# A change to a kernel

A Trainium2 kernel in Tile. Each change is traced through the code before it is run; then its result is given, and at the end why.

## The inputs

From the reference program:

~~~python
D_MODEL = 1024
BATCH = 1
SEQ = 256
DEPTH = 1
D_RNN = 1024
RNN_BLOCKS = 16
RNN_BW = D_RNN // RNN_BLOCKS
CONV_W = 4
LRU_C = 8.0
N_HEADS = 16
N_KV = 4
HEAD_DIM = 64
GROUP = N_HEADS // N_KV
WINDOW = 128
BLOCK_Q = 128
Q_DIM = N_HEADS * HEAD_DIM
KV_DIM = N_KV * HEAD_DIM
N_EXPERTS = 32
TOP_K = 4
D_FF = 1024
SWIGLU_LIMIT = 7.0
SWIGLU_ALPHA = 1.702
MOE_BLOCK = 128
EPS = 1e-6
SPLITS = (D_RNN, D_RNN, Q_DIM, KV_DIM, KV_DIM, D_MODEL, D_MODEL)
D_IN = sum(SPLITS)
kernel_name = "hybrid_rglru_swa_sink_moe_block"
_drawn_inputs = setup_inputs
def setup_inputs(seed: int = 0) -> dict:
    key = jax.random.key(seed)
    ks = jax.random.split(key, 24)
    f32 = jnp.float32
    L = DEPTH
    def nrm(k, shape, scale):
        return jax.random.normal(k, shape, f32) * scale
    def gain(k, shape):
        return 1.0 + 0.05 * jax.random.normal(k, shape, f32)
    u = jax.random.uniform(ks[12], (L, D_RNN), f32, 0.9, 0.999)
    sig = u ** (1.0 / LRU_C)
    rg_lambda = jnp.log(sig) - jnp.log1p(-sig)
    return {
        "x": nrm(ks[0], (BATCH, SEQ, D_MODEL), 1.0),
        "c": nrm(ks[1], (BATCH, D_MODEL), 1.0),
        "w_ada": nrm(ks[2], (L, D_MODEL, 6 * D_MODEL), 0.5 * D_MODEL ** -0.5),
        "b_ada": nrm(ks[3], (L, 6 * D_MODEL), 0.02),
        "norm_pre_mix": gain(ks[4], (L, D_MODEL)),
        "norm_post_mix": gain(ks[5], (L, D_MODEL)),
        "norm_pre_ffn": gain(ks[6], (L, D_MODEL)),
        "norm_post_ffn": gain(ks[7], (L, D_MODEL)),
        "w_in": nrm(ks[8], (L, D_MODEL, D_IN), D_MODEL ** -0.5),
        "b_in": nrm(ks[9], (L, D_IN), 0.02),
        "conv_w": nrm(ks[10], (L, CONV_W, D_RNN), CONV_W ** -0.5),
        "conv_b": nrm(ks[11], (L, D_RNN), 0.02),
        "rg_w_a": nrm(ks[13], (L, RNN_BLOCKS, RNN_BW, RNN_BW), RNN_BW ** -0.5),
        "rg_b_a": nrm(ks[14], (L, D_RNN), 0.02),
        "rg_w_x": nrm(ks[15], (L, RNN_BLOCKS, RNN_BW, RNN_BW), RNN_BW ** -0.5),
        "rg_b_x": nrm(ks[16], (L, D_RNN), 0.02),
        "rg_lambda": rg_lambda,
        "attn_sinks": nrm(ks[17], (L, N_HEADS), 0.5),
        "w_o_rnn": nrm(ks[18], (L, D_RNN, D_MODEL), D_RNN ** -0.5),
        "w_o_attn": nrm(ks[19], (L, Q_DIM, D_MODEL), Q_DIM ** -0.5),
        "w_out": nrm(ks[20], (L, D_MODEL, D_MODEL), D_MODEL ** -0.5),
        "router_w": nrm(ks[21], (L, D_MODEL, N_EXPERTS), D_MODEL ** -0.5),
        "router_b": nrm(ks[22], (L, N_EXPERTS), 0.01),
        "moe_w1": nrm(jax.random.fold_in(ks[23], 0), (L, N_EXPERTS, D_MODEL, 2 * D_FF), D_MODEL ** -0.5),
        "moe_b1": nrm(jax.random.fold_in(ks[23], 1), (L, N_EXPERTS, 2 * D_FF), 0.02),
        "moe_w2": nrm(jax.random.fold_in(ks[23], 2), (L, N_EXPERTS, D_FF, D_MODEL), D_FF ** -0.5),
        "moe_b2": nrm(jax.random.fold_in(ks[23], 3), (L, N_EXPERTS, D_MODEL), 0.02),
    }
def setup_inputs(seed=0):
    import zlib
    import numpy as np
    out = dict(_drawn_inputs(seed))
    spreads = {}
    factors = {'norm_post_ffn': 4.123,
     'rg_b_a': 8.0,
     'rg_b_x': 8.0,
     'attn_sinks': 4.331,
     'router_b': 3.359,
     'moe_b1': 8.0,
     'moe_b2': 8.0}
    for name, (base, spread) in spreads.items():
        noise = np.random.default_rng([zlib.crc32(name.encode()), seed]).standard_normal(out[name].shape)
        drawn = base * np.exp(spread * noise) if base else spread * noise
        out[name] = __import__('jax').numpy.asarray(drawn.astype(out[name].dtype))
    for name, factor in factors.items():
        out[name] = (out[name] * factor).astype(out[name].dtype)
    return out
~~~

## The kernel

This version passes the check below. Parts that the changes do not touch are left out, as marked.

~~~python
import math
from contextlib import ExitStack
import concourse.bass as bass
import concourse.tile as tile
from concourse import mybir
from concourse._compat import with_exitstack
F32 = mybir.dt.float32
F32R = mybir.dt.float32r
I32 = mybir.dt.int32
AF = mybir.ActivationFunctionType
OP = mybir.AluOpType
AX = mybir.AxisListType
ENG = mybir.EngineType
P = 128
D = 1024
S = 256
KC = D // P
NH = 16
# ... lines 19 to 24 stand in the diff
RING = 18
WARM = 5
KW = (2, 2, 1)
NEG = -1.0e30
PLAN = {0: ('', 'g0 s1'), 1: ('', 'h0 c1 s0 c0'), 2: ('A', 'g1 m1 A'), 3: ('R1 A M00 m0', 'h1 A R0 X00'), 4: ('d1 M01', 's3 X01'), 5: ('d0 M02', 'X02 E00 D0 A M10 A'), 6: ('', 'M11 N00 X10 M12'), 7: ('E01 s2 X11 N01', 'X12 T000 A'), 8: ('P00 T010', 'E10 c2 A T011'), 9: ('P01 m2', 'N10 c3 E11'), 10: ('', 'N11 D1 g3 q0 q1 S0 T100'), 11: ('P10 A T110', 'R2 T111 g2 m3'), 12: ('R3 P11', 'h2 A'), 13: ('S1', 'h3 d2 D2 d3 D3 A'), 14: ('', 'q2 S2 q3 y0 S3'), 15: ('A y2', ''), 16: ('y1', 'A'), 17: ('', 'A y3'), 19: ('', 'A A')}
ISSUE = {-1: 'wwaww', 0: 'aw', 2: 'w', 5: 'a', 8: 'aw', 11: 'w', 14: 'aa', 19: 'aw', 21: 'w', 22: 'aw', 28: 'w', 29: 'w', 31: 'w', 33: 'a', 36: 'aa', 37: 'aw', 42: 'w', 43: 'wawwa', 49: 'w', 50: 'w', 52: 'awa', 54: 'w', 60: 'w', 64: 'e', 69: 'ww', 71: 'e', 72: 'e', 74: 'e', 76: 'eee'}
BIG = 3.0e38
VEC = {}
_o = 0
for _n, _w in (("b_ada", 48), ("n_pre_mix", 8), ("n_post_mix", 8), ("n_pre_ffn", 8), ("n_post_ffn", 8),
               ("b_xr", 8), ("b_gr", 8), ("b_q", 8), ("b_k", 2), ("b_ga_r", 8), ("b_ga_a", 8),
               ("cw0", 8), ("cw1", 8), ("cw2", 8), ("cw3", 8), ("cb", 8), ("rba", 8), ("rbx", 8), ("lam", 8)):
# ... lines 37 to 42 left out
def tile_hybrid_block(ctx: ExitStack, tc: tile.TileContext, x_in, c, vecs, rows, w_ada, w_g1, w_qk, w_v, w_gate,
                      w_bd, w_or, w_oa, w_o, w_router, w1, b1, w2, b2, out):
    nc = tc.nc
    consts = ctx.enter_context(tc.tile_pool(name="consts", bufs=1))
    big = ctx.enter_context(tc.tile_pool(name="big", bufs=1))
    ring = ctx.enter_context(tc.tile_pool(name="ring", bufs=RING))
    sm = ctx.enter_context(tc.tile_pool(name="sm", bufs=2))
    psum = ctx.enter_context(tc.tile_pool(name="psum", bufs=1, space=bass.MemoryType.PSUM))
    before_experts = ExitStack()
    tmp = before_experts.enter_context(tc.tile_pool(name="tmp", bufs=5))
    ctx.enter_context(tc.manual_schedule())
    def wtile(src, shape, queue=nc.sync):
        t = ring.tile([P] + list(shape), F32, name="w", tag="w")
        queue.dma_start(out=t, in_=src)
        return t
    def rtile(shape, name):
        return ring.tile([P] + list(shape), F32, name=name, tag="w")
    def t2(shape=(512,), parts=P, name="t2"):
        return tmp.tile([parts] + list(shape), F32, name=name, tag="t2")
    def bank(tag, shape=(512,), parts=P):
        return psum.tile([parts] + list(shape), F32, name="bank_" + tag, tag=tag, bufs={"p": 3, "a": 5}[tag])
    x = big.tile([P, 2, D], F32, name="x", tag="x")
    cs = rtile((2, D), "cs")
    cb, sc_ = cs[:, 0], cs[:, 1]
    nc.sync.dma_start(out=cb, in_=bass.AP(tensor=c.tensor, offset=c.offset, ap=[[0, P], [1, D]]))
    for t in range(2):
        nc.sync.dma_start(out=x[:, t], in_=x_in[:, t])
    wada = [ring.tile([P, 2, D], F32, name="w", tag="w")]
    for n in range(2):
        nc.sync.dma_start(out=wada[0][:, n], in_=w_ada[0, :, n])
    vec = tmp.tile([P, NVEC], F32, name="vec", bufs=1)
    nc.scalar.dma_start(out=vec, in_=vecs)
    def v(name, j=None):
        o, w = VEC[name]
        return vec[:, o:o + w] if j is None else vec[:, o + j:o + j + 1]
    small = consts.tile([P, 8], F32, name="small")
# ... lines 79 to 82 left out
    b = bank("p")
# ... lines 84 to 86 left out
    nc.gpsimd.iota(diff, pattern=[[1, P]], base=0, channel_multiplier=-1, allow_small_or_imprecise_dtypes=True)
    ident = consts.tile([P, P], F32, name="ident")
    nc.vector.tensor_scalar(ident, diff, 0.0, None, op0=OP.is_equal)
    iota = consts.tile([P, S], F32, name="iota")
    nc.gpsimd.iota(iota, pattern=[[1, S]], base=0, channel_multiplier=0, allow_small_or_imprecise_dtypes=True)
    nd = t2((P + S,), name="nd")
    nd0, nd1 = nd[:, :P], nd[:, P:]
    nc.gpsimd.iota(nd0, pattern=[[1, P]], base=0, channel_multiplier=-1, allow_small_or_imprecise_dtypes=True)
    nc.gpsimd.affine_select(out=nd0, in_=nd0, pattern=[[-1, P]], compare_op=OP.is_ge, fill=NEG, base=0,
                            channel_multiplier=1)
    nc.gpsimd.iota(nd1, pattern=[[1, S]], base=-P, channel_multiplier=-1, allow_small_or_imprecise_dtypes=True)
    nc.gpsimd.affine_select(out=nd1, in_=nd1, pattern=[[-1, S]], compare_op=OP.is_ge, fill=NEG, base=P,
                            channel_multiplier=1)
    nc.gpsimd.affine_select(out=nd1, in_=nd1, pattern=[[1, S]], compare_op=OP.is_ge, fill=NEG, base=-1,
                            channel_multiplier=-1)
# ... lines 102 to 104 left out
    lt = consts.tile([P, 4, 8], F32, name="lt")
    ada = consts.tile([P, 48], F32, name="ada")
    junk = rtile((2, D), "junk")
    nc.scalar.activation(junk[:, 0], x[:, 0], AF.Square, accum_out=ssq[:, 0:1])
    nc.vector.scalar_tensor_tensor(junk[:, 1], x[:, 1], 1.0, x[:, 1], op0=OP.mult, op1=OP.mult,
                                   accum_out=ssq[:, 1:2])
    def ada_dot(wt, n, j):
        nc.vector.scalar_tensor_tensor(wt[:, n], wt[:, n], 1.0, sc_, op0=OP.mult, op1=OP.mult,
                                       accum_out=ada[:, j:j + 1])
    rt = sm.tile([P, 2], F32, name="rs")
    nc.scalar.activation(rt, ssq, AF.Sqrt, bias=eps, scale=1.0 / D)
    nc.vector.reciprocal(rt, rt)
    xn = rtile((2, D), "xn")
# ... lines 118 to 121 left out
    for i in range(4):
        b = bank("a", (2, S))
# ... lines 124 to 130 left out
    scb = consts.tile([P, KC], F32, name="scb")
# ... lines 132 to 135 left out
    am = consts.tile([P, 2, KC], F32, name="am")
    xr = big.tile([P, KC, S + 3], F32, name="xr", tag="A")
    nc.vector.memset(xr[:, :, 0:3], 0.0)
    def split(w, pool=True, mid=lambda: None):
        hi, lo = [ring.tile([P, 2 * D], F32R, name=n_, tag="w") for n_ in ("hi", "lo")]
        parts = []
        for h in range(2):
            c_ = slice(h * D, (h + 1) * D)
# ... lines 144 to 146 left out
            (nc.gpsimd if h and pool else nc.vector).tensor_tensor(lo[:, c_], w[:, c_], hi[:, c_], op=OP.subtract)
            parts.append((hi[:, c_], lo[:, c_]))
        return parts
    THREE = ((0, 0), (0, 1), (1, 0))
    def mm3(o, w, z, start, stop, **kw):
        for i, (m, n) in enumerate(THREE):
            nc.tensor.matmul(o, w[m], z[n], start=start and i == 0, stop=stop and i == 2, **kw)
    hTh = big.tile([P, KC, S], F32R, name="hTh", tag="h")
    hTl = ring.tile([P, KC, S], F32R, name="hTl", tag="w")
    def split_h(k):
        nc.scalar.activation(hTh[:, k], hT[k], AF.Copy)
        nc.vector.tensor_tensor(hTl[:, k], hT[k], hTh[:, k], op=OP.subtract)
# ... lines 159 to 172 left out
    g1b = [bank("p") for _ in range(3)] + [bank("a") for _ in range(5)]
# ... lines 174 to 176 left out
    for k in range(KC):
        if k:
            wada.append(rtile((2, D), "w"))
# ... lines 180 to 184 left out
        for h in range(2):
            nc.sync.dma_start(out=wt[:, h * D:(h + 1) * D], in_=w_g1[k, :, h * D:(h + 1) * D])
# ... lines 187 to 193 left out
        if k < PLAIN:
            for f in range(16):
                nc.tensor.matmul(g1(f), wt[:, f * P:(f + 1) * P], hT[k], start=k == 0 and f % 2 == 0, stop=False,
                                 skip_group_check=True)
        else:
            whl = split(wt, mid=lambda: split_h(k))
            for h in range(2):
                for i, (m, n) in enumerate(THREE):
                    for f in range(8):
                        nc.tensor.matmul(g1(8 * h + f), whl[h][m][:, f * P:(f + 1) * P], (hTh, hTl)[n][:, k], start=False,
                                         stop=k == KC - 1 and i == 2, skip_group_check=True)
        if 4 <= k < 4 + PLAIN:
            split_h(k - 4)
    gr = big.tile([P, KC, S], F32, name="gr", tag="gr")
    qT = big.tile([P, KC, S], F32, name="qT", tag="q")
    kT = big.tile([P, 2, S], F32, name="kT", tag="k")
    vv = big.tile([P, 2, S], F32, name="vv", tag="v")
# ... lines 211 to 213 left out
    def mm_pair(w, z, mid, late=False):
        b = bank("p", (2, S))
        turns = [(n, i, k) for n in range(2) for i in range(3) for k in range(KC)]
        if late:
            turns.sort(key=lambda t: t[2])
        for j, (n, i, k) in enumerate(turns):
# ... lines 220 to 222 left out
            nc.tensor.matmul(b[:, n], w[n][m][:, k * P:(k + 1) * P], z[l][:, k],
                             start=k == 0 and i == 0 and (n == 0 or not late), stop=k == KC - 1 and i == 2,
                             skip_group_check=True)
        return b
    def mm_v(w, z, mid):
        mid()
        b = bank("p", (2, S))
# ... lines 230 to 234 left out
    def ev_k(b):
        for n in range(2):
            nc.scalar.activation(kT[:, n], b[:, n], AF.Identity, bias=v("b_k", n))
# ... lines 238 to 244 left out
    def ev_gate(i, b):
        if i % 4 == 0:
            mgate[i // 4] = big.tile([P, KC, S], F32, name="mgate", tag="A" if i >= 4 else "sgr")
        for n in range(2):
            f = 2 * (i % 4) + n
            nc.scalar.activation(mgate[i // 4][:, f], b[:, n], AF.Tanh, scale=0.5,
                                 bias=v("b_ga_r" if i >= 4 else "b_ga_a", f))
# ... lines 252 to 333 left out
    def att_mm(pr, st):
        blk, gs = STEPS[st]
        n = P * (blk + 1)
        bb = [bank("a", (len(gs), n)) for _ in range(2)]
# ... lines 338 to 367 left out
    def att_exp(pr, half):
        if half == 0:
            nc.scalar.activation(ess[pr], ess[pr], AF.Exp)
        for blk, gs in STEPS:
            t = att_tile(pr, half, blk, gs[0])
            for i, g in enumerate(gs):
                h = half * 4 + g
                nc.scalar.activation(t[:, i], t[:, i], AF.Exp, bias=nms[pr][:, blk, h:h + 1],
                                     accum_out=dens[pr][:, blk, h:h + 1])
# ... lines 377 to 398 left out
    def att_apply(pr, blk):
# ... lines 400 to 405 left out
        if not ya:
            ya.append(big.tile([P, KC, S], F32R, name="ya", tag="q"))
            ya.append(ring.tile([P, KC, S], F32R, name="ya", tag="w"))
# ... lines 409 to 414 left out
    order = [(E // 2 + i) % E for i in range(E)]
    w_in_, whl, w1_first = {}, {}, []
# ... lines 417 to 419 left out
    def issue(point):
        for kind in ISSUE.get(point, ""):
# ... lines 422 to 426 left out
            else:
                m = len(w_in_)
                w_in_[m] = wtile(W[m], (2048,))
# ... lines 430 to 445 left out
    row = tmp.tile([P, NROW], F32, name="row", bufs=1)
    nc.sync.dma_start(out=cb, in_=w_bd)
    nc.sync.dma_start(out=row, in_=bass.AP(tensor=rows.tensor, offset=rows.offset, ap=[[0, P], [1, NROW]]))
    rw = tmp.tile([P, KC, E], F32, name="rw", bufs=1)
# ... lines 450 to 452 left out
    for f in range(8):
        b_ = g1b[f // 2][:, (f % 2) * S:(f % 2 + 1) * S]
        nc.scalar.activation(xr[:, f, 3:], b_, AF.Identity, bias=v("b_xr", f))
    bks = {}
    def run(tasks):
        for task in tasks.split():
# ... lines 459 to 461 left out
            elif kind == "m":
                bks[task] = rnn_mm(*n)
            elif kind == "R":
                rnn_gates(*n, bks.pop("m" + task[1:]))
            elif kind == "M":
                bks[task] = att_mm(*n)
            elif kind == "X":
                att_max(*n, bks.pop("M" + task[1:]))
            elif kind == "T":
                att_turn(n[0], n[1], n[2:])
            else:
                {"s": conv_start, "c": conv, "g": gelu, "h": gelu2, "d": decay, "D": decay2, "q": mult_sqrt, "S": scan,
# ... lines 474 to 478 left out
    def merge_r(i, b):
        if not mgp:
            mgp.extend(big.tile([P, KC, S], F32R, name="mgp", tag=tag) for tag in ("sgr", "gr"))
# ... lines 482 to 486 left out
        nc.vector.tensor_tensor(mgp[1][:, c_], mg[:, c_], mgp[0][:, c_], op=OP.subtract)
# ... lines 488 to 490 left out
    for i in range(22):
        if i == 14:
            mg = big.tile([P, KC, S], F32, name="mg", tag="h")
        mid, after = PLAN.get(i, ("", ""))
# ... lines 495 to 501 left out
    gm, a2, gf, sh2 = ada[:, 16:24], ada[:, 32:40], ada[:, 40:48], ada[:, 24:32]
# ... lines 503 to 505 left out
    def spread(dst, col):
        for i in range(2):
            b = bank("p")
            for n in range(4):
                k = 4 * i + n
                nc.tensor.transpose(b[:, n * P:(n + 1) * P], col[:, k:k + 1].to_broadcast([P, P]), ident)
            nc.scalar.activation(dst(i), b, AF.Copy)
    rws = big.tile([P, 2, D], F32, name="rws", tag="h")
    b2s = [big.tile([E, 512], F32, name="b2s", tag=tag) for tag in ("k", "v")]
    for i in range(2):
        nc.scalar.dma_start(out=b2s[i], in_=b2[:, i * 512:(i + 1) * 512])
    b1t, b1r = [t2() for _ in range(2)], consts.tile([P, 2, 512], F32R, name="b1r")
# ... lines 518 to 520 left out
    sel = consts.tile([P, 64], F32R, name="sel")
    nc.vector.tensor_tensor(sel, ident[:, 0:64], ident[:, 64:128], op=OP.add)
    sel2 = consts.tile([64, E], F32R, name="sel2")
    nc.vector.tensor_tensor(sel2, ident[:64, 0:E], ident[:64, E:2 * E], op=OP.add)
    slot = consts.tile([P, 2], F32, name="slot")
    nc.gpsimd.iota(slot[:, 0:1], pattern=[[0, 1]], base=0, channel_multiplier=1, allow_small_or_imprecise_dtypes=True)
    nc.vector.tensor_scalar(slot[:, 1:2], slot[:, 0:1], float(CAP), -float(CAP), op0=OP.is_ge, op1=OP.mult)
    nc.vector.tensor_tensor(slot[:, 0:1], slot[:, 0:1], slot[:, 1:2], op=OP.add)
    for h in range(2):
        nc.scalar.activation(b1r[:, h], b1t[h], AF.Copy)
        nc.vector.tensor_tensor(b1r[64:, h], b1t[h][64:], b1r[64:, h], op=OP.subtract)
    counts_ = t2((2, P), name="before")
    before, ones = counts_[:, 0], counts_[:, 1]
    nc.gpsimd.iota(before, pattern=[[1, P]], base=0, channel_multiplier=-1, allow_small_or_imprecise_dtypes=True)
    nc.vector.tensor_scalar(before, before, 0.0, None, op0=OP.is_gt)
    nc.vector.memset(ones, 1.0)
    ht = rtile((2, D), "ht")
    h2T = big.tile([P, 2, KC, P], F32, name="h2T", tag="A")
    lg = consts.tile([P, 2, E + 4], F32, name="lg")
    nc.gpsimd.memset(lg[:, :, E:], -BIG)
    top = consts.tile([P, 2, 8], F32, name="top")
    mk = consts.tile([P, 2, E + 4], F32, name="mk")
    gate = consts.tile([P, 2, E], F32, name="gate")
    gslot = consts.tile([P, 4], F32, name="gslot")
    mask = consts.tile([P, 2, E], F32, name="mask")
    pos = consts.tile([P, 2, E], F32, name="pos")
    sums = consts.tile([P, 2, 4], F32, name="sums")
    mixb = {(t, h): bank("a") for t in range(2) for h in range(2)}
# ... lines 549 to 556 left out
    def square(src, t, i):
        j = t2()
        nc.scalar.activation(j, src, AF.Square, accum_out=sums[:, t, i:i + 1])
    def first_half(t, i, e=EPS):
        part = sm.tile([P, 1], F32, name="part")
        nc.vector.tensor_scalar(part, sums[:, t, i:i + 1], 1.0 / D, e, op0=OP.mult, op1=OP.add)
        return part
    def rstd2(t, i, part=None):
        part = first_half(t, i) if part is None else part
        r = sm.tile([P, 1], F32, name="rs2")
        nc.scalar.activation(r, sums[:, t, i + 1:i + 2], AF.Sqrt, bias=part, scale=1.0 / D)
# ... lines 568 to 593 left out
    def turn_h2(t):
        for h in range(2):
            b = bank("p", (4, P))
# ... lines 597 to 602 left out
    def shifts():
        b = bank("p", (E,))
        for k in range(KC):
            nc.tensor.matmul(b, sh2[:, k:k + 1].to_broadcast([P, P]), rw[:, k], start=k == 0, stop=k == KC - 1)
        nc.vector.tensor_tensor(row[:, 272:304], row[:, 272:304], b, op=OP.add)
    def logits(t):
        lb = bank("p", (E,))
# ... lines 610 to 612 left out
    def choose(t, lb):
        nc.vector.tensor_tensor(lg[:, t, :E], lb, row[:, 272:304], op=OP.add)
        nc.vector.max(out=top[:, t], in_=lg[:, t, :E])
        nc.vector.memset(top[:, t, 4:8], -BIG)
        nc.vector.match_replace(out=mk[:, t], in_to_replace=top[:, t], in_values=lg[:, t], imm_value=BIG)
        nc.vector.tensor_scalar(mask[:, t], mk[:, t, :E], 1.0e38, None, op0=OP.is_ge)
    def number(t):
        pb = bank("p", (E,))
# ... lines 621 to 623 left out
        nc.vector.scalar_tensor_tensor(pos[:, t], pb, 1.0, mask[:, t], op0=OP.add, op1=OP.mult)
        nc.vector.tensor_scalar(pos[:, t], pos[:, t], -1.0, None, op0=OP.add)
    def weigh():
        nc.vector.tensor_scalar(nv, top[:, :, 0], -1.0, None, op0=OP.mult)
        for t in range(2):
            nc.scalar.activation(gate[:, t], lg[:, t, :E], AF.Exp, bias=nv[:, t:t + 1])
        for t in range(2):
            nc.vector.scalar_tensor_tensor(gate[:, t], gate[:, t], 1.0, mask[:, t], op0=OP.mult, op1=OP.mult,
                                           accum_out=den_g[:, t:t + 1])
        nc.vector.reciprocal(den_g, den_g)
        for t in range(2):
            nc.vector.tensor_scalar(gate[:, t], gate[:, t], den_g[:, t:t + 1], None, op0=OP.mult)
    xgs = {}
    hts = []
    def split_tokens():
        hth = big.tile([P, 2, D], F32R, name="hth", tag="q")
        htl = ring.tile([P, 2, D], F32R, name="htl", tag="w")
        for t in range(2):
            nc.scalar.activation(hth[:, t], ht[:, t], AF.Copy)
            nc.gpsimd.tensor_tensor(htl[:, t], ht[:, t], hth[:, t], op=OP.subtract)
# ... lines 644 to 650 stand in the diff
            for t in range(2):
                slots(b, t, pms[:, t])
            xgs[b] = (big.tile([P, KC, 4, CAP], F32, name="xg", tag="A" if b % 2 else "gr"), pms)
        xg, pms = xgs[b]
        if ps is None:
            ps = bank("p", (2, 4 * CAP))
        for n in range(2):
            f = 2 * i + n
            parts = hts or [ht]
            for t in ts:
                for j, z in enumerate(parts):
                    nc.tensor.matmul(ps[:, n], z[:, t, f * P:(f + 1) * P], pms[:, t].rearrange("p a b -> p (a b)"),
                                     start=t == 0 and n == 0 if len(ts) == 1 else t == 0 and j == 0,
                                     stop=t == 1 and j == len(parts) - 1, skip_group_check=len(ts) == 1)
        if ts[-1] == 1:
            for n in range(2):
# ... lines 667 to 672 stand in the diff
            for t in range(2):
                w_out(t, range(2 * i - 44, 2 * i - 42))
        if i == 22:
            shifts()
            spread(lambda i: rws[:, 0, halves(i)], gm)
        if i == 23:
            spread(lambda i: rws[:, 1, halves(i)], a2)
            nc.scalar.activation(warm, eps, AF.Sqrt)
    def keep_warm(n):
        for _ in range(n):
            nc.tensor.matmul(warm_b, ident, rws[:, 0, halves(0)], start=True, stop=True)
    b0 = order[0] // 4
    pm0 = t2((2, 4, CAP))
# ... lines 686 to 690 left out
    warm_b = bank("a")
# ... lines 692 to 696 left out
    slots(b0, 0, pm0[:, 0])
    xgs[b0] = (None, pm0)
# ... lines 699 to 701 left out
    pss = [gather(b0, i, (0,), bank("a", (2, 4 * CAP))) for i in range(2)]
    choose(1, lb)
    number(1)
    pss += [gather(b0, i, (0,), bank("a", (2, 4 * CAP))) for i in range(2, 4)]
    slots(b0, 1, pm0[:, 1])
    xgs[b0] = (big.tile([P, KC, 4, CAP], F32, name="xg", tag="A" if b0 % 2 else "gr"), pm0)
    gather(b0, 0, (1,), pss[0])
    nb = bank("p", (E,))
    for t in range(2):
        nc.tensor.matmul(nb, ones, mask[:, t], start=t == 0, stop=t == 1)
    cnt = consts.tile([P, E], F32, name="cnt")
    nc.vector.tensor_copy(cnt, nb)
# ... lines 714 to 719 stand in the diff
        rank = t3("ys", (n,))
# ... lines 721 to 726 stand in the diff
        nc.vector.max(out=jobs[:, 8:16], in_=rank)
        nc.vector.tensor_scalar(job_e, jobs, -1.0, float(n), op0=OP.mult, op1=OP.add)
        nc.vector.tensor_scalar(job_s, job_e, float(E), None, op0=OP.is_ge)
        nc.vector.tensor_scalar(job_4e, job_e, float(2 * E), None, op0=OP.is_ge)
        nc.vector.tensor_tensor(job_s, job_s, job_4e, op=OP.add)
        nc.vector.scalar_tensor_tensor(job_e, job_s, -float(E), job_e, op0=OP.mult, op1=OP.add)
        nc.vector.tensor_scalar(job_e, job_e, float(E - 1), None, op0=OP.min)
        nc.vector.tensor_scalar(job_s, job_s, 1.0, float(CAP), op0=OP.add, op1=OP.mult)
        nc.vector.tensor_scalar(job_4e, job_e, 4.0, None, op0=OP.mult)
        nc.vector.tensor_copy(job_i[:, 0], jobs[0:1])
        nc.vector.tensor_copy(job_i[:, 1], job_e[0:1])
    before_experts.close()
    tmp2 = ctx.enter_context(tc.tile_pool(name="tmp2", bufs=1))
    def t3(tag, shape=(512,), dtype=F32):
# ... lines 741 to 749 stand in the diff
            if k == KC - 1:
                for i, o in enumerate(bb):
                    hs = bias(i)
                    for j, (m, z) in enumerate(hs):
                        nc.tensor.matmul(o, m.rearrange("p a b -> p (a b)"), z, start=False, stop=False)
            for i, o in enumerate(bb):
                for q in range(2):
                    c0 = i * D + q * 512
                    nc.tensor.matmul(o[q * CAP:(q + 1) * CAP], xk(k), w1t[k][:, c0:c0 + 512], start=k == 0,
# ... lines 759 to 768 stand in the diff
        nc.vector.scalar_tensor_tensor(li, li, 1.0, gl, op0=OP.add, op1=OP.mult)
        nc.vector.tensor_tensor(li, li, s, op=OP.mult)
        return li
    def turned(li):
        n = li.shape[-1] // P
        ps = bank("p", (n, P))
        for j in range(n):
            nc.tensor.transpose(ps[:, j], li[:, j * P:(j + 1) * P], ident)
        return ps
    def turn(li, aT):
        nc.scalar.activation(aT, turned(li), AF.Copy)
    def second(aT, w2t, ks=range(KC), y=None):
        y = y or bank("a")
        for k in ks:
            for q in range(2):
                nc.tensor.matmul(y[q * CAP:(q + 1) * CAP], aT[:, k % 4, k // 4 * CAP:(k // 4 + 1) * CAP],
                                 w2t[k // 2][:, k % 2, q * 512:(q + 1) * 512], start=k == 0, stop=k == KC - 1)
        return y
    def gated(y, G):
        hi, lo = [tmp2.tile([P, 512], F32R, name="ys", tag=tag, bufs=1) for tag in ("ys", "gl")]
        nc.scalar.activation(hi, y, AF.Copy, scale=G[1])
        nc.vector.scalar_tensor_tensor(lo, y, G[1], hi, op0=OP.mult, op1=OP.subtract)
        return hi, lo
    def combine(G, ys, ts=range(2)):
        for t in ts:
            b = [bank("p") for _ in range(2)]
            for i in (1, 0):
                for q in range(2):
                    qs = slice(q * CAP, (q + 1) * CAP)
                    nc.tensor.matmul(b[q], G[0][qs, t * P:(t + 1) * P], ys[i][qs], start=i == 1, stop=i == 0)
            for q in range(2):
                d = ff[:, t, halves(q)]
                nc.vector.tensor_tensor(d, d, b[q], op=OP.add)
    bt = consts.tile([64, 2, S], F32R, name="bt")
    def rows_turned():
        ps = bank("p", (2, S), 64)
        for i, z in enumerate((pos, gate)):
            for t in range(2):
                z2 = t3("gl", (2, E))
                nc.vector.tensor_copy(z2, z[:, t, None, :].to_broadcast([P, 2, E]))
                nc.tensor.transpose(ps[:, i, t * P:(t + 1) * P], z2.rearrange("p a b -> p (a b)"), ident)
        gT = t3("pm", (S,))
        nc.vector.tensor_copy(gT[:E], ps[:E, 1])
        nc.scalar.activation(bt, ps, AF.Copy)
        nc.vector.tensor_tensor(bt[E:, 1], ps[E:, 1], bt[E:, 1], op=OP.subtract)
        nc.vector.tensor_scalar(bt[E:, 0], ps[E:, 0], 0.0, None, op0=OP.mult)
        return gT
    def spots0(row_of, i=0, G=None, first_slot=None):
        ps = bank("p", (2, S))
        nc.tensor.matmul(ps, row_of.to_broadcast([64, P]), bt, start=True, stop=True)
        if G is None:
            G = tmp2.tile([P, S], F32R, name="G", tag="G", bufs=1)
        g = gslot[:, i:i + 1]
        if first_slot is None:
            nc.vector.tensor_scalar(G, ps[:, 0], slot[:, 0:1], None, op0=OP.is_equal)
        else:
            nc.vector.tensor_scalar(G, ps[:, 0], first_slot, slot[:, 0:1], op0=OP.subtract, op1=OP.is_equal)
        nc.vector.scalar_tensor_tensor(t3("pg", (S,)), G, 1.0, ps[:, 1], op0=OP.mult, op1=OP.mult,
                                       accum_out=g)
        return G, g
    def bias2(gT):
        for t in range(2):
            for h in range(2):
# ... lines 832 to 853 stand in the diff
    w1ts[e] = w1_load(e)
    bb = None
    xk = lambda e: lambda k: xgs[e // 4][0][:, k, e % 4]
    gather(b0, 1, (1,), pss[1])
    b1_ = bias1(e)
    bb = first(xk(e), w1ts[e], b1_, range(0, 2))
    gather(b0, 2, (1,), pss[2])
    bb = first(xk(e), w1ts[e], b1_, range(2, 4), bb)
    gather(b0, 3, (1,), pss[3])
    bb = first(xk(e), w1ts[e], b1_, range(4, 8), bb)
    weigh()
    act[e] = swiglu(bb)
    rest = lambda: None
    for n in range(1, E - 1):
        p_, e = order[n - 1], order[n]
# ... lines 869 to 877 stand in the diff
            bb = first(xk(e), w1ts[e], b1_, range(1, 4), bb)
            tail = rtile((2048,), "tail")
# ... lines 880 to 904 stand in the diff
    w1ts[e], w2ts[p_], w2ts[e] = w1_load(e), w2_load(p_), w2_load(e)
    b1_ = bias1(e)
    bb = first(xk(e), w1ts[e], b1_, range(0, 1))
# ... lines 908 to 924 stand in the diff
        w1t, w2t = job_w, [t_.rearrange("p (a f) -> p a f", a=2) for t_ in job_w[:4]]
        for k in range(KC):
            nc.gpsimd.dma_start(out=w1t[k], in_=w1[bass.ds(e, 1), k].rearrange("o p f -> (o p) f"))
        eq, at = t3("pg", (E,)), sm.tile([P, 2], F32, name="at")
        nc.vector.tensor_scalar(eq, iota[:, :E], job_e[:, j:j + 1], None, op0=OP.is_equal)
        for t in range(2):
# ... lines 931 to 952 stand in the diff
        aT = t3("aT", (4, P))
        turn(swiglu(bb), aT)
        G = spots0(row_of, first_slot=job_s[:, j:j + 1])
        combine(G, gated(second(aT, w2t, y=job_b[2]), G))
    def left(j):
        return nc.values_load(job_i[:, 0, j:j + 1], engines=working, min_val=0, max_val=3 * E,
                              skip_runtime_bounds_check_because="the rank of a pair")
    with tc.If(left(0) > 0):
        job(0)
        for j in range(1, JOBS):
            with tc.If(left(j) > 0):
                job(j)
    act[e] = swiglu(bb)
    nc.scalar.activation(warm, eps, AF.Sqrt)
    y = second(aT_p, w2ts[p_], range(0, 2), bank("p"))
    aT_e = t3("aT", (4, P))
    turn(act[e], aT_e)
    y = second(aT_p, w2ts[p_], range(2, 4), y)
    fb = {(t, h): bank("a") for t in range(2) for h in range(2)}
    for (t, h), b in fb.items():
        nc.tensor.matmul(b, ident, ff[:, t, halves(h)], start=True, stop=False, skip_group_check=True)
    def combine_last(G, ys, stop):
        for i, t, h in ((0, 0, 0), (0, 0, 1), (0, 1, 0), (1, 0, 0), (1, 0, 1), (0, 1, 1), (1, 1, 0), (1, 1, 1)):
            qs = slice(h * CAP, (h + 1) * CAP)
            nc.tensor.matmul(fb[t, h], G[0][qs, t * P:(t + 1) * P], ys[i][qs], start=False, stop=stop and i == 1,
                             skip_group_check=True)
    ys = gated(second(aT_p, w2ts[p_], range(4, 8), y), Gs[0])
    y = second(aT_e, w2ts[e], range(0, 2), bank("p"))
    combine_last(Gs[0], ys, False)
    combine_last(Gs[1], gated(second(aT_e, w2ts[e], range(2, 8), y), Gs[1]), True)
    os, junk = [rtile((2, 2, 512), n_) for n_ in ("os", "junk")]
    def out_square(t, h):
        nc.scalar.activation(junk[:, t, h], fb[t, h], AF.Square, accum_out=sums[:, t, h:h + 1])
# ... lines 986 to 1011 left out
def kernel(**inputs):
# ... lines 1013 to 1024 left out
    cut = np.cumsum([0, D, D, D, 256, 256, D, D])
# ... lines 1026 to 1028 left out
    def pairs(w):
        n = w.shape[1] // 256
        return w.reshape(KC, P, n, 2, P).transpose(2, 1, 3, 0, 4)
    ada_order = [j for k in range(8) for j in (k, 8 + k)] + list(range(16, 48))
    w_ada = a["w_ada"].T.reshape(48, P, D)[ada_order].reshape(24, 2, P, D).transpose(0, 2, 1, 3)
# ... lines 1034 to 1038 left out
    bd = np.stack([a[n].reshape(KC, 2, 64, 64).transpose(1, 2, 0, 3).reshape(P, KC, 64)
                   for n in ("rg_w_a", "rg_w_x")], axis=1).reshape(P, D)
    apart = lambda z: np.concatenate([z[..., 0::2], z[..., 1::2]], axis=-1)
    arrays = {
        "x": a["x"].reshape(2, P, D).transpose(1, 0, 2),
# ... lines 1044 to 1054 left out
        "w_o": a["w_out"].reshape(4, 2, P, D).transpose(0, 2, 1, 3).reshape(4, P, 2 * D),
        "w_router": a["router_w"].reshape(KC, P, E).transpose(1, 0, 2),
        "w1": apart(a["moe_w1"]).reshape(E, KC, P, 2 * D),
        "b1": apart(a["moe_b1"]).reshape(4 * E, 512),
        "w2": a["moe_w2"].reshape(E, 4, 2, P, D).transpose(0, 1, 3, 2, 4),
# ... lines 1060 to 1063 left out
    args = [nc.dram_tensor(k, z.shape, F32, kind="ExternalInput").ap() for k, z in arrays.items()]
    args.append(nc.dram_tensor("out_0_dram", (S, D), F32, kind="ExternalOutput").ap())
# ... lines 1066 to 1069 left out
~~~

## The check

Each version is built for the chip and then run in the instruction-level simulator with its race detector on. The run must end, and the outputs must be finite and agree with the reference within bounds. A version can fail by a data race, a semaphore race, a deadlock, NaN or inf, wrong values, a read of memory that it has not written, or a refusal by the build. The simulator fills memory that was never written with NaN and refuses most reads of bytes that still belong to an earlier tile. Tile gives a tile its slot at its first write; tiles of one tag take their slots in the order in which the code first writes them, while other ready work may be reordered; a deadlock over slots is found when the kernel is built.

## Change 1, to the kernel above

~~~diff
--- before.py
+++ after.py
@@ -19,6 +19,7 @@
 E = 32
 CAP = 64
 JOBS = 15
+WIDE = 20
 EPS = 1e-6
 LIMIT = 7.0
 ALPHA = 1.702
@@ -644,7 +645,7 @@
         hts.extend((hth, htl))
     def slots(b, t, out):
         nc.vector.tensor_tensor(out, iota[:, None, 0:CAP].to_broadcast([P, 4, CAP]),
-                                pos[:, t, 4 * b:4 * b + 4, None].to_broadcast([P, 4, CAP]), op=OP.is_equal)
+                                (pos if b == b0 else posw)[:, t, 4 * b:4 * b + 4, None].to_broadcast([P, 4, CAP]), op=OP.is_equal)
     def gather(b, i, ts=range(2), ps=None):
         if b not in xgs:
             pms = t3("pm", (2, 4, CAP), F32R)
@@ -667,6 +668,20 @@
                 f = 2 * i + n
                 nc.scalar.activation(xg[:, f].rearrange("p e s -> p (e s)"), ps[:, n], AF.Identity, bias=sh2[:, f:f + 1])
         return ps
+    def gather_by(at, xg, tag):
+        pms = t3(tag, (2, CAP), F32R)
+        for t in range(2):
+            nc.vector.tensor_scalar(pms[:, t], iota[:, :CAP], at[:, t:t + 1], None, op0=OP.is_equal)
+        ps = bank("p", (KC, CAP))
+        turns = [(f, t, z_) for f in range(KC) for t in range(2) for z_ in hts]
+        for i, (f, t, z_) in enumerate(turns):
+            nc.tensor.matmul(ps[:, f], z_[:, t, f * P:(f + 1) * P], pms[:, t], start=i == 0, stop=i == len(turns) - 1,
+                             skip_group_check=True)
+        nc.vector.tensor_tensor(xg, ps, sh2[:, :, None].to_broadcast([P, KC, CAP]), op=OP.add)
+    def gather_more(e, xg):
+        at = sm.tile([P, 2], F32, name="at")
+        nc.vector.tensor_scalar(at, posw[:, :, e], float(CAP), None, op0=OP.subtract)
+        gather_by(at, xg, "pm")
     for i in range(22, 26):
         step(i, None)
         if i < 24:
@@ -714,6 +729,35 @@
     jobs = consts.tile([P, 16], F32, name="jobs")
     job_e, job_4e, job_s = [consts.tile([P, 16], F32, name=n_) for n_ in ("job_e", "job_4e", "job_s")]
     job_i = consts.tile([1, 2, 16], I32, name="job_i")
+    swap = consts.tile([P, 4, E], F32, name="swap")
+    z, not_wide, tab, tab4 = [swap[:, i] for i in range(4)]
+    tab_i = consts.tile([1, E], I32, name="tab_i")
+    by = consts.tile([P, 4], F32, name="by")
+    posw = consts.tile([P, 2, E], F32, name="posw")
+    sel2w = consts.tile([64, E], F32R, name="sel2w")
+    over = consts.tile([P, 1], F32, name="over")
+    nc.vector.memset(over, float(CAP))
+    def swap_wide():
+        key, junk = t3("gl", (E,)), t3("ys", (E,))
+        w = order[WIDE]
+        nc.vector.scalar_tensor_tensor(key, cnt, float(E), iota[:, :E], op0=OP.mult, op1=OP.subtract)
+        nc.vector.memset(key[:, 4 * b0:4 * b0 + 4], -BIG)
+        nc.vector.max(out=top[:, 0], in_=key)
+        nc.vector.tensor_scalar(z, key, top[:, 0, 0:1], None, op0=OP.is_equal)
+        nc.vector.tensor_scalar(not_wide, z, -1.0, 1.0, op0=OP.mult, op1=OP.add)
+        nc.vector.tensor_scalar(z[:, w:w + 1], z[:, w:w + 1], -1.0, None, op0=OP.add)
+        def dot(a, b, out):
+            nc.vector.scalar_tensor_tensor(junk[:a.shape[0]], a, 1.0, b, op0=OP.mult, op1=OP.mult, accum_out=out)
+            nc.vector.tensor_scalar(out, out, -1.0, None, op0=OP.mult)
+        dot(iota[:, :E], z, by[:, 0:1])
+        nc.vector.scalar_tensor_tensor(tab, z, by[:, 0:1], iota[:, :E], op0=OP.mult, op1=OP.add)
+        nc.vector.tensor_copy(tab_i, tab[0:1])
+        nc.vector.tensor_scalar(tab4, tab, 4.0, None, op0=OP.mult)
+        for t in range(2):
+            dot(pos[:, t], z, by[:, t + 1:t + 2])
+            nc.vector.scalar_tensor_tensor(posw[:, t], z, by[:, t + 1:t + 2], pos[:, t], op0=OP.mult, op1=OP.add)
+        dot(sel2, z[:64], by[:64, 3:4])
+        nc.vector.scalar_tensor_tensor(sel2w, z[:64], by[:64, 3:4], sel2, op0=OP.mult, op1=OP.add)
     def list_jobs():
         v, n = t3("gl", (3, E)), 3 * E
         flat = v.rearrange("p a b -> p (a b)")
@@ -721,6 +765,7 @@
         nc.vector.tensor_scalar(rank, iota[:, :n], -1.0, float(n), op0=OP.mult, op1=OP.add)
         for r in range(3):
             nc.vector.tensor_scalar(v[:, r], cnt, float(CAP * (r + 1)), None, op0=OP.is_gt)
+        nc.vector.tensor_tensor(v[:, 0], v[:, 0], not_wide, op=OP.mult)
         nc.vector.tensor_tensor(flat, flat, rank, op=OP.mult)
         nc.vector.max(out=jobs[:, 0:8], in_=flat)
         nc.vector.match_replace(out=rank, in_to_replace=jobs[:, 0:8], in_values=flat, imm_value=0.0)
@@ -741,9 +786,25 @@
         return tmp2.tile([P] + list(shape), dtype, name=tag, tag=tag, bufs=1)
     picks = {}
     def pick(e):
-        picks[e] = tmp2.tile([P, 2, 2, CAP], F32R, name="pick", tag="pick", bufs=2)
+        picks[e] = tmp2.tile([P, 2, 2, CAP], F32R, name="pick", tag="pick", bufs=1)
         nc.gpsimd.tensor_copy(picks[e].rearrange("p a b s -> p (a b) s"),
                               sel[:, 4 * e % 64:4 * e % 64 + 4, None].to_broadcast([P, 4, CAP]))
+    for_bias = consts.tile([P, 8], F32, name="for_bias")
+    nc.gpsimd.iota(for_bias, pattern=[[CAP, 2], [-1, 4]], base=0, channel_multiplier=1,
+                   allow_small_or_imprecise_dtypes=True)
+    high = consts.tile([P, 2], F32, name="high")
+    nc.gpsimd.iota(high[:, 0:1], pattern=[[0, 1]], base=0, channel_multiplier=1, allow_small_or_imprecise_dtypes=True)
+    nc.vector.tensor_scalar(high[:, 1:2], high[:, 0:1], float(CAP), -float(CAP), op0=OP.is_ge, op1=OP.mult)
+    nc.vector.tensor_scalar(for_bias, for_bias, high[:, 1:2], None, op0=OP.add)
+    nc.vector.tensor_scalar(high[:, 1:2], high[:, 0:1], float(E), -float(E), op0=OP.is_ge, op1=OP.mult)
+    nc.vector.tensor_tensor(high[:, 0:1], high[:, 0:1], high[:, 1:2], op=OP.add)
+    turn_of = [0]
+    def bias_by(four, picked=None):
+        if picked is None:
+            turn_of[0] += 1
+            picked = big.tile([P, 8, CAP], F32R, name="pick", tag=("k", "v")[turn_of[0] % 2])
+        nc.vector.tensor_scalar(picked, for_bias[:, :, None].to_broadcast([P, 8, CAP]), four, None, op0=OP.is_equal)
+        return lambda i: [(picked[:, 4 * h + 2 * i:4 * h + 2 * i + 2], b1r[:, h]) for h in range(2)]
     def first(xk, w1t, bias, ks=range(KC), bb=None):
         bb = bb or (bank("a"), bank("a"))
         for k in ks:
@@ -759,10 +820,12 @@
                                      stop=k == KC - 1)
         return bb
     def bias1(e):
+        if e // 4 != b0:
+            return bias_by(tab4[:, e:e + 1])
         pick(e)
         return lambda i: [(picks[e][:, i], b1r[:, e // 16])]
-    def swiglu(bb):
-        gl, s, li = t3("gl"), t3("ys"), t3("li")
+    def swiglu(bb, li=None):
+        gl, s, li = t3("gl"), t3("ys"), t3("li") if li is None else li
         nc.vector.tensor_scalar(gl, bb[0], LIMIT, None, op0=OP.min)
         nc.scalar.activation(s, gl, AF.Sigmoid, scale=ALPHA)
         nc.vector.tensor_scalar(li, bb[1], LIMIT, -LIMIT, op0=OP.min, op1=OP.max)
@@ -832,22 +895,29 @@
                 b = bank("p")
                 nc.tensor.matmul(b, gT[:E, t * P:(t + 1) * P], b2s[h], start=True, stop=True)
                 nc.scalar.activation(ff[:, t, halves(h)], b, AF.Copy)
+    def by_place(e, w, form):
+        if e // 4 == b0:
+            return lambda k: w[e, k]
+        f = nc.values_load(tab_i[:, e:e + 1], engines=[ENG.SP], min_val=0, max_val=E - 1,
+                           skip_runtime_bounds_check_because="a permutation of the experts")
+        return lambda k: w[bass.ds(f, 1), k].rearrange(form)
     def w1_load(e, spaces=()):
-        ts = w1_first if e == order[0] else []
+        ts, src = w1_first if e == order[0] else [], by_place(e, w1, "o p f -> (o p) f")
         for k in range(len(ts), KC):
             if k < KC - len(spaces):
-                ts.append(wtile(w1[e, k], (2 * D,)))
+                ts.append(wtile(src(k), (2 * D,)))
             else:
                 t = big.tile([P, 2 * D], F32, name="w", tag=spaces[k - KC])
-                nc.sync.dma_start(out=t, in_=w1[e, k])
+                nc.sync.dma_start(out=t, in_=src(k))
                 ts.append(t)
         return ts
     def w2_load(e):
-        ts = [wtile(w2[e, k], (2, D)) for k in range(3 if e == order[-1] else 4)]
+        src = by_place(e, w2, "o p a f -> (o p) a f")
+        ts = [wtile(src(k), (2, D)) for k in range(3 if e == order[-1] else 4)]
         if e == order[-1]:
             ts.append(rtile((2, D), "w"))
             for i in range(2):
-                nc.sync.dma_start(out=ts[3][:, i], in_=w2[e, 3, :, i])
+                nc.sync.dma_start(out=ts[3][:, i], in_=src(3)[:, i])
         return ts
     act, w1ts, w2ts = {}, {}, {}
     e = order[0]
@@ -869,9 +939,11 @@
         if n == 1:
             gT = rows_turned()
             split_tokens()
+            swap_wide()
             list_jobs()
         w1ts[e] = w1_load(e, ("sgr", "h", "A") if n == 1 else ())
         b1_ = bias1(e)
+        wide1, wide2 = n == WIDE, n == WIDE + 1
         bb = first(xk(e), w1ts[e], b1_, range(0, 1))
         rest()
         if n == E - 2:
@@ -880,25 +952,49 @@
             gfr = tail[:, :D].rearrange("p (a b) -> p a b", a=2)
             spread(lambda i: gfr[:, i], gf)
             Gt = tmp2.tile([P, 2, S], F32R, name="G", tag="pm", bufs=1)
-            Gs = [spots0(sel2[:, f:f + 1], 2 + i, Gt[:, i]) for i, f in enumerate(order[-2:])]
+            Gs = [spots0(sel2w[:, f:f + 1], 2 + i, Gt[:, i]) for i, f in enumerate(order[-2:])]
             aT_p = tail[:, D:D + 512].rearrange("p (a b) -> p a b", a=4)
             bb = first(xk(e), w1ts[e], b1_, range(4, 8), bb)
+        elif wide1:
+            more_bb = first(lambda k: more_x[:, k], w1ts[e], b1_, range(0, 1))
+            for k in range(1, KC):
+                bb = first(xk(e), w1ts[e], b1_, (k,), bb)
+                more_bb = first(lambda k: more_x[:, k], w1ts[e], b1_, (k,), more_bb)
         else:
             bb = first(xk(e), w1ts[e], b1_, range(1, 8), bb)
         w2ts[p_] = w2_load(p_)
         aT = t3("aT", (4, P))
         turn(act[p_], aT)
-        G = spots0(sel2[:, p_:p_ + 1])
+        if wide2:
+            turn(more_act, more_aT)
+        row_of = sel2[:, p_:p_ + 1] if p_ // 4 == b0 else sel2w[:, p_:p_ + 1]
+        G = spots0(row_of)
+        if wide2:
+            more_G = spots0(row_of, 1, tmp2.tile([P, S], F32R, name="G", tag="pick", bufs=1), over)
         act[e] = swiglu(bb)
+        if wide1:
+            more_act = swiglu(more_bb, more_act)
         if n == 1:
             ff = big.tile([P, 2, D], F32, name="ff", tag="h")
             bias2(gT)
-        ys = gated(second(aT, w2ts[p_]), G)
+        if wide2:
+            y = more_y = None
+            for k in range(KC):
+                y, more_y = second(aT, w2ts[p_], (k,), y), second(more_aT, w2ts[p_], (k,), more_y)
+            combine(more_G, gated(more_y, more_G))
+        else:
+            y = second(aT, w2ts[p_])
+        ys = gated(y, G)
         if n < E - 4:
             for i in (0, 1) if n == 1 else (n % 4,):
                 gather(order[n - n % 4 + 4] // 4, i)
         if n == E - 2:
             turn(act[e], aT_p)
+        if n == WIDE - 1:
+            more = big.tile([P, 3, 512], F32, name="more", tag="sgr")
+            more_x, more_act, more_aT = more[:, 0].rearrange("p (a b) -> p a b", a=KC), more[:, 1], \
+                more[:, 2].rearrange("p (a b) -> p a b", a=4)
+            gather_more(order[WIDE], more_x)
         combine(G, ys, ts=(0,))
         rest = lambda G=G, ys=ys: combine(G, ys, ts=(1,))
     p_, e = order[-2:]
@@ -908,17 +1004,9 @@
     rest()
     bb = first(xk(e), w1ts[e], b1_, range(1, 8), bb)
     working = [ENG.PE, ENG.Activation, ENG.DVE, ENG.Pool]
+    job_pick = big.tile([P, 8, CAP], F32R, name="pick", tag="k" if turn_of[0] % 2 else "v")
     job_b = [bank("a") for _ in range(3)]
     job_w = [rtile((2 * D,), "w") for _ in range(KC)]
-    for_bias = consts.tile([P, 8], F32, name="for_bias")
-    nc.gpsimd.iota(for_bias, pattern=[[CAP, 2], [-1, 4]], base=0, channel_multiplier=1,
-                   allow_small_or_imprecise_dtypes=True)
-    high = consts.tile([P, 2], F32, name="high")
-    nc.gpsimd.iota(high[:, 0:1], pattern=[[0, 1]], base=0, channel_multiplier=1, allow_small_or_imprecise_dtypes=True)
-    nc.vector.tensor_scalar(high[:, 1:2], high[:, 0:1], float(CAP), -float(CAP), op0=OP.is_ge, op1=OP.mult)
-    nc.vector.tensor_scalar(for_bias, for_bias, high[:, 1:2], None, op0=OP.add)
-    nc.vector.tensor_scalar(high[:, 1:2], high[:, 0:1], float(E), -float(E), op0=OP.is_ge, op1=OP.mult)
-    nc.vector.tensor_tensor(high[:, 0:1], high[:, 0:1], high[:, 1:2], op=OP.add)
     def job(j):
         e = nc.values_load(job_i[:, 1, j:j + 1], engines=[ENG.Pool], min_val=0, max_val=E - 1,
                            skip_runtime_bounds_check_because="limited to the last expert")
@@ -931,22 +1019,11 @@
             nc.vector.scalar_tensor_tensor(t3("li", (E,)), eq, 1.0, pos[:, t], op0=OP.mult, op1=OP.mult,
                                            accum_out=at[:, t:t + 1])
         nc.vector.tensor_scalar(at, at, job_s[:, j:j + 1], None, op0=OP.subtract)
-        pms = t3("gl", (2, CAP), F32R)
-        for t in range(2):
-            nc.vector.tensor_scalar(pms[:, t], iota[:, :CAP], at[:, t:t + 1], None, op0=OP.is_equal)
-        ps = bank("p", (KC, CAP))
-        turns = [(f, t, z) for f in range(KC) for t in range(2) for z in hts]
-        for i, (f, t, z) in enumerate(turns):
-            nc.tensor.matmul(ps[:, f], z[:, t, f * P:(f + 1) * P], pms[:, t], start=i == 0, stop=i == len(turns) - 1,
-                             skip_group_check=True)
         xg = t3("aT", (KC, CAP))
-        nc.vector.tensor_tensor(xg, ps, sh2[:, :, None].to_broadcast([P, KC, CAP]), op=OP.add)
+        gather_by(at, xg, "gl")
         row_of = sm.tile([64, 1], F32R, name="row_of")
         nc.vector.tensor_scalar(row_of, high[:64, 0:1], job_e[:64, j:j + 1], None, op0=OP.is_equal)
-        picked = t3("gl", (8, CAP), F32R)
-        nc.vector.tensor_scalar(picked, for_bias[:, :, None].to_broadcast([P, 8, CAP]), job_4e[:, j:j + 1], None,
-                                op0=OP.is_equal)
-        bias = lambda i: [(picked[:, 4 * h + 2 * i:4 * h + 2 * i + 2], b1r[:, h]) for h in range(2)]
+        bias = bias_by(job_4e[:, j:j + 1], job_pick)
         bb = first(lambda k: xg[:, k], w1t, bias, bb=job_b[:2])
         for k in range(4):
             nc.gpsimd.dma_start(out=w2t[k], in_=w2[bass.ds(e, 1), k].rearrange("o p a f -> (o p) a f"))
~~~

### Trace

1. Hunks in order.
 - `WIDE = 20` is a new constant.
 - `slots` reads `posw` for blocks other than `b0`.
 - `gather_by` and `gather_more` use tag "pm" or "gl", one "p" bank and `sm` "at".
 - New consts are `swap`, `tab_i`, `by`, `posw`, `sel2w` and `over`. `swap_wide` uses "gl", "ys" and `top[:, 0]`.
 - `list_jobs` multiplies row 0 by `not_wide`.
 - `pick` goes from 2 bufs to 1, `for_bias` and `high` move up, and `bias_by` puts tiles on big tags "k" and "v".
 - `swiglu` takes an optional `li`.
 - `w1_load` and `w2_load` take a register index through `tab_i` on SP.
 - The loop gains the `wide1` and `wide2` paths and `more` on tag "sgr".
 - `job` uses `job_pick` and `gather_by`.

2. Constants. `order` is 16..31 then 0..15, so `b0` = 4, `order[0..3]` = 16..19 and `order[20]` = 4 (block 1). `slots(b0, ...)` runs before `posw` holds data, but its conditional evaluates only `pos` there. The first other block is gathered at the end of n = 1, after `swap_wide()`, so its data exist.

3. Is the swap arithmetic right? Let m be the busiest expert and w = 4. `key` = 32·cnt − index has no ties, and the memset excludes 16..19. `z` becomes onehot(m) − onehot(w). `dot(iota, z)` gives m − w, negated to w − m. `tab[m]` = m + (w − m) = w, and `tab[w]` = w − (w − m) = m. If m = w, `z` is zero and nothing moves. `posw[m]` = pos[m] + (pos[w] − pos[m]), which is correct. `sel2w` follows the same formula per row on 64 partitions; `junk[:a.shape[0]]` matches that. All values are small integers, exact in fp32 and unharmed in F32R.

4. `not_wide` is taken from `z` before the −1 at w, so it is 0 exactly at m. Row 0 of `v` stands for slots 64..127 of the real expert m. Rows 1 and 2 still go to jobs with real ids, `pos` and `high`. Slots 64..127 must then be served by the wide path; step 8 checks this.

5. Does `max(out=top[:, 0])` destroy something needed? `weigh()` reads `top[:, :, 0]` before the loop, so its reader is earlier. "gl" in `swap_wide` follows z2 of `rows_turned`; `gT` sits in "pm", which `swap_wide` leaves alone. The outer `z` is used only in `swap_wide` among the printed lines; `gather`, `gated` and `rows_turned` do not take it free.

6. Dynamic loads. `by_place` returns `w[e, k]` for 16..19. n = 4 is the first `values_load` in `w1_load`, and n = 5 in `w2_load`. `tab_i` is written by VectorE at n = 1, so SP waits on older work: no cycle. `w[bass.ds(f, 1), k]` is (1, P, 2D), rearranged to (P, 2D), the form the job uses. For w2, (1, P, 2, D) becomes (P, 2, D), and `src(3)[:, i]` is (P, D). Queue SP is HWDGE, with no cast or accumulation: legal per the Trainium skill on DMA engines. There are about 55 short-lived register loads, each used at once by the following DMAs.

7. Bias. At n = 0..3 `pick` has one slot. The matmuls reading the previous pick are emitted before the next `bias1`, so the Pool write waits on earlier work and closes. From n = 4 `bias_by` runs: call 1 takes "v", call 28 (n = 31) takes "k". Tags "k" and "v" held `b2s`, last read in `bias2` at n = 1. A tile is 8·64·4 = 2048 bytes, and kT's is 2·256·4 = 2048. Column 4h+2i+q equals 4·tab at row (p mod 64) + 64h = 4·tab + 2i + q, as `sel` picks for b0. `tab4` and `for_bias` exist by then. `turn_of[0]` = 28 is even, so `job_pick` takes "v", whose n = 30 tile is finished. It is first written inside the If, as `job_w` is, and its slot depends only on prior matmuls.

8. Wide data. At n = 19 the block 1 gather with i = 3 is emitted before `gather_more`, so the block's `pm` has had its last read when the new "pm" tile is written. `at` = posw − 64, so only slots 64..127 match 0..63; unrouted tokens give −65. `more` is 3·512 floats on "sgr", smaller than 2048; its last tenant is the w1 tile of n = 1. All 512 columns of `more_x` are written by one tensor_tensor, of `more_act` by `swiglu`, and of `more_aT` by `turn`.

9. PSUM at n = 20: `bb` takes two "a" banks and `more_bb` two, then both `swiglu` calls read them before `second` needs its one; five slots hold all. At n = 21: `bb` two, `y` and `more_y` two. The interleaved groups lie in different banks, so their start bits do not clear each other; the Trainium skill on PSUM limits the clearing to one bank and the written quadrants. In `first`, k = 0 starts and k = 7 adds the bias and stops, once for each pair.

10. Tags at n = 21. `turn(more_act, ...)` uses a "p" bank. `G` is on "G" and `more_G` on "pick", 256 floats as the picks were, dead since n = 3. `gslot` index 1 differs from 0. `over` is 64, so ps − 64 == p mod 64: the right slots. The previous `ys` is consumed by `rest()` before `swiglu` writes "gl" and "ys". `gated(more_y)` and its full `combine` precede `gated(y)`, which waits on older PE reads. `more_act` and `act[e]` occupy different memory. Slots 64..127 of m are thus added exactly once.

11. Last experts. `Gs` uses `sel2w` for 14 and 15, matching their `tab` loads, `tab4` bias and `posw` gather. For p_ in b0 `row_of` is from `sel2`, equal to `sel2w` there.

12. Space. New consts take 512 + 128 + 256 + 128 + two small padded tiles of about 32 each, near 1088 bytes; `pick` gives back 1024. `for_bias` and `high` were already in consts. If `tmp2` is the larger of the two stacked pools (about 13.3 KiB after, by its tags, against about 12.9 KiB for `tmp` with NROW at least 304), net growth is near 64 bytes. NROW and some tiles are left out, so the full total cannot be formed.

13. Job. In `gather_by(at, xg, "gl")`, `xg` on "aT" is written only after `pms` and the matmuls; no later tile of "aT" precedes its last read in `first`. `job_pick` is rewritten per job with its readers tracked.

14. Weighing. No fault was found. The riskiest new access is the SP register load of `tab_i`, closed by `swap_wide()` at n = 1 against first use at n = 4. The remaining doubts are the tight SBUF total and the builder's handling of many SP register loads. The forecast is a pass.

Verdict before the run: it passes the check (chance of passing: 82 in 100).

### Result

The version passed the check. It also gave the right result on a Trainium2 chip.

## Why change 1 passed

A near version deadlocked:

~~~text
DeadlockException: Deadlock detected!
Tile gl_5719 (needed by I-5720, InstTensorScalarPtr from kernel.py::674) is waiting for a slot of tag 'gl' (without tag= or offset=, a tile's tag is its name) of pool 'tmp2' (bufs=1); all of that tag's slots are held by ys_5702.
Tile w_5965 (needed by I-5966, InstDMACopy from kernel.py::57) is waiting for a slot of tag 'w' (without tag= or offset=, a tile's tag is its name) of pool 'ring' (bufs=18); all of that tag's slots are held by htl_3026, w_5767, w_5769, w_5771, w_5773, w_5775, w_5777, w_5779, w_5781, w_5872, w_5874, w_5876, w_5878, w_5955, w_5957, w_5959, w_5961, w_5963.
[cut]
~~~

From that version to this one:

~~~diff
--- before.py
+++ after.py
@@ -19,5 +19,5 @@
 E = 32
 CAP = 64
-JOBS = 1
+JOBS = 15
 WIDE = 20
 EPS = 1e-6
@@ -669,6 +669,6 @@
                 nc.scalar.activation(xg[:, f].rearrange("p e s -> p (e s)"), ps[:, n], AF.Identity, bias=sh2[:, f:f + 1])
         return ps
-    def gather_by(at, xg):
-        pms = t3("gl", (2, CAP), F32R)
+    def gather_by(at, xg, tag):
+        pms = t3(tag, (2, CAP), F32R)
         for t in range(2):
             nc.vector.tensor_scalar(pms[:, t], iota[:, :CAP], at[:, t:t + 1], None, op0=OP.is_equal)
@@ -682,5 +682,5 @@
         at = sm.tile([P, 2], F32, name="at")
         nc.vector.tensor_scalar(at, posw[:, :, e], float(CAP), None, op0=OP.subtract)
-        gather_by(at, xg)
+        gather_by(at, xg, "pm")
     for i in range(22, 26):
         step(i, None)
@@ -1021,5 +1021,5 @@
         nc.vector.tensor_scalar(at, at, job_s[:, j:j + 1], None, op0=OP.subtract)
         xg = t3("aT", (KC, CAP))
-        gather_by(at, xg)
+        gather_by(at, xg, "gl")
         row_of = sm.tile([64, 1], F32R, name="row_of")
         nc.vector.tensor_scalar(row_of, high[:64, 0:1], job_e[:64, j:j + 1], None, op0=OP.is_equal)
~~~

The weak place is the end of the trip `n == WIDE - 1`, where `gather_more(order[WIDE], more_x)` runs between `ys = gated(y, G)` and the two combines. `gated` puts its `lo` tile, also named "ys", on tag "gl" with `bufs=1`. Its readers come later in the code: `combine(G, ys, ts=(0,))`, then `rest` with `ts=(1,)` in the next trip.

The near version wrote `pms = t3("gl", (2, CAP), F32R)`. The message shows `gl_5719` waiting, at an InstTensorScalarPtr, for the slot held by `ys_5702`. That slot is freed only after both combines, which come later in code order than the gather that needs `pms`. The rule comes from the build model and the message: where `manual_schedule` fixes each engine's order, a tile of a one-slot tag whose first write stands before the last reader of its predecessor cannot get the slot if that reader stands behind work that needs the new tile, as the combines' matmuls here stand behind the gather's. The waiting `w_5965` DMA is likely a consequence.

Here `gather_by(at, xg, "pm")` takes "pm". Its previous tile is block 1's `pms`, whose last read is `gather(..., 3)`, emitted earlier in the same trip because `n % 4` is 3 at `n` = 19. The next "pm" tile comes at `n` = 20, after the wide gather's matmuls. "gl" is thus left to `ys` until `rest()` has run, before `swiglu` takes it.

The trace in hindsight. Step 8 decided it: the block 1 gather with `i` = 3 ends the use of "pm" before `gather_more` writes there. It did not say why "gl" would have failed, though step 10 states that `ys` is consumed by `rest()` before `swiglu` reuses the tag.

Step 12 is false in "about 13.3 KiB after": tags "gl", "ys", "li", "pm" and "aT" at 2048 bytes and "pg", "G" and "pick" at 1024 make 13,312 bytes, which is 13.0 KiB. The net growth of 64 bytes stands under its own condition.

Steps 5 and 12 leaned on left-out lines. The result settles the doubts about SBUF space and the many SP register loads, and the chip run gave the right result too.

To carry over. When a gather or other step is added between a producer and the last reader of its tiles, check for each one-slot tag it takes that the last reader of the tag's current tile stands earlier in the code, counting readers deferred to the next trip.
